# A change to a kernel

A Trainium2 kernel in raw Bass. Each change is traced through the code before it is run; then its result is given, and at the end why.

## The inputs

From the reference program:

~~~python
D_MODEL = 2048
BATCH = 1
SEQ = 256
DEPTH = 1
N_MIXERS = 4
GROUP_WIDTH = D_MODEL // N_MIXERS
N_HEADS_GLA = 4
N_HEADS_GDN = 4
N_POOL_GROUPS = 4
N_HEADS_FOX = 4
HEAD_DIM = GROUP_WIDTH // 4
GLA_KEY_DIM = HEAD_DIM // 2
GLA_GATE_RANK = 16
GLA_GATE_TAU = 16.0
GDN_CONV = 4
POOL_WINDOWS = (2, 4, 8, 16)
POOL_GROUP_DIM = GROUP_WIDTH // N_POOL_GROUPS
CHUNK = 64
FOX_BLOCK = 128
D_FF = 256 * int(math.ceil(8 * D_MODEL / 3 / 256))
FFN_CONV = 3
EPS = 1e-6
IN_SPLITS = (
    N_HEADS_GLA * GLA_KEY_DIM,
    N_HEADS_GLA * GLA_KEY_DIM,
    GROUP_WIDTH,
    GROUP_WIDTH,
    GLA_GATE_RANK,
    3 * GROUP_WIDTH,
    GROUP_WIDTH,
    N_HEADS_GDN,
    N_HEADS_GDN,
    GROUP_WIDTH,
    GROUP_WIDTH,
    GROUP_WIDTH,
    GROUP_WIDTH,
    N_HEADS_FOX,
)
IN_WIDTH = sum(IN_SPLITS)
SPLIT_IDX = tuple(sum(IN_SPLITS[:i + 1]) for i in range(len(IN_SPLITS) - 1))
HEAD_DIM_2 = 64
NSA_HEADS = 16
NSA_KV_HEADS = 2
NSA_HPG = NSA_HEADS // NSA_KV_HEADS
NEG = -1e30
def setup_inputs(seed=0):
    out = dict(first_inputs(seed))
    for name, value in second_inputs(seed + 1).items():
        if name != "x":
            out[name + "_2"] = value
    return out
def setup_inputs(seed=0):
    import zlib
    import numpy as np
    out = dict(_drawn_inputs(seed))
    spreads = {}
    factors = {'gla_w_lr': 3.4,
     'gla_b_lr': 8.0,
     'gla_norm': 4.491,
     'gdn_a_log': 6.163,
     'gdn_norm': 5.134,
     'pool_scale': 3.726,
     'fox_f_bias': 116.848,
     'ffn_conv_b': 8.0,
     'attn_norm_2': 7.218,
     'cmp_pos_k_2': 8.0,
     'sinks_2': 38.136,
     'ffn_norm_2': 41.7,
     'final_norm_2': 22.082,
     'cmp_pos_v_2': 8.0}
    for name, (base, spread) in spreads.items():
        noise = np.random.default_rng([zlib.crc32(name.encode()), seed]).standard_normal(out[name].shape)
        drawn = base * np.exp(spread * noise) if base else spread * noise
        out[name] = jnp.asarray(drawn.astype(out[name].dtype))
    for name, factor in factors.items():
        out[name] = (out[name] * factor).astype(out[name].dtype)
    return out
~~~

## The kernel

This version passes the check below. Parts that the changes do not touch are left out, as marked.

~~~python
from contextlib import ExitStack
import concourse.bass as bass
import numpy as np
from concourse import mybir
ALU = mybir.AluOpType
ACT = mybir.ActivationFunctionType
F32 = mybir.dt.float32
I32 = mybir.dt.int32
U32 = mybir.dt.uint32
X_AXIS = mybir.AxisListType.X
P = 128
T = 256
NT = T // P
D = 2048
KT = D // P
# ... lines 16 to 19 left out
DK = 64
CH = 64
SUB = 16
# ... lines 23 to 91 left out
    at, off = {}, 0
    for name, c in cols.items():
        at[name] = (off, c.shape[1])
        off += c.shape[1]
    return at, np.concatenate([np.asarray(c, np.float32) for c in cols.values()], axis=1)
# ... lines 97 to 116 left out
        self.eng, self.at, self.own, self.n, self.turn = eng, at, own, {}, None
    def __call__(self, ins, name=None, wait=True):
# ... lines 119 to 125 left out
        self.per, self.turn, self.before = per, i, dict(self.n)
# ... lines 127 to 132 left out
def build(nc, a, out, scratch, shifted):
    ctx = ExitStack()
    sb = lambda n, s, d=F32: ctx.enter_context(nc.sbuf_tensor(n, s, d))
    sems = {}
    def sem(name):
        name = STEP_OF[name][0] if name in STEP_OF else name
        if name not in sems:
            sems[name] = ctx.enter_context(nc.semaphore(name))
        return sems[name]
    def at(name, n):
        return sem(name), n + STEP_OF[name][1] if name in STEP_OF else n
# ... lines 144 to 153 left out
    hT = sb("hT", [P, KT, T])
# ... lines 155 to 162 left out
    ps = ctx.enter_context(nc.psum_tensor("ps", [P, 8, NB], F32))
    flat_proj = proj[:].rearrange("p t n -> p (t n)")
    def carve(base, sizes):
        views, off = {}, 0
        for name, shape in sizes.items():
            n = int(np.prod(shape))
            v = base[:, off:off + n]
            if len(shape) == 2:
                v = v.rearrange("p (a b) -> p a b", b=shape[1])
            elif len(shape) == 3:
                v = v.rearrange("p (a b c) -> p a b c", b=shape[1], c=shape[2])
            views[name] = v
            off += n
        assert off <= base.shape[1], (off, base.shape)
        return views
    fox = carve(arena[:], {
        "q": (4, T), "k": (4, T), "z": (1, 8), "e": (1, 8), "l": (1, 8), "cum": (1, 8), "decay": (4, 384), "logit": (4, 384),
        "max": (1, 8), "sum": (1, 8), "rec": (1, 8), "pT": (4, 384)})
    pool = carve(hT[:].rearrange("p k t -> p (k t)"), {"u": (4, T + 16), "w": (4, T + 16), "w2": (4, T + 16), "pw": (4, P), "w_lr": (1, T)})
# ... lines 182 to 185 left out
    mod = carve(arena[:], {"ring": (4, 2, MB), "acc": (4, MB)})
    mod |= carve(arena[:, 4608:], {"late": (4, 2, MB)})
    MOD_UNITS = KT // 2
    MOD_EARLY = 10 * MOD_UNITS
    flat_hT = hT[:].rearrange("p k t -> p (k t)")
    pair_buf = lambda n: (gla["pair"][:, 0], flat_hT[:, 0:1024], gla["pair"][:, 1], flat_hT[:, 1024:2048])[n]
    pair_view = lambda n: pair_buf(n).rearrange("p (s b t) -> p s b t", s=8, b=T // SUB)
    key_blocks = lambda t, i: proj[:, t, POOL_U + 512 * i:POOL_U + 512 * (i + 1)].rearrange("p (c m) -> p c m", c=4)
    far_scratch = proj[:, :, POOL_U + 1536:POOL_U + 1920]
    far_k = lambda i: far_scratch[:, :, 32 * i * (i - 1):32 * i * (i + 1)].rearrange("p g (c s) -> p g c s", c=4)
    far_q = proj[:, :, GLA_Q:GLA_Q + 192].rearrange("p g (c b t) -> p g c b t", c=4, b=SUBS - 1)
    gate_pairs = gates[:].rearrange("p g (q b n) -> p (g q) b n", b=2, n=NB)
    w_lr = pool["w_lr"][0:16, 0, :]
    gla = carve(arena[:], {
        "q": (2, T), "k": (2, T), "gate": (4, T), "lr": (1, T), "z": (2, T), "e": (2, T), "b": (2, T), "pair": (2, 2048),
        "v": (4, 512), "att": (2, T), "qe": (2, T), "ke": (2, T), "ke_tok": (8, P), "state": (2, P)})
    TURNS = [(FOX_Q, P, 2, "act"), (FOX_Q + 256, P, 2, "act"), (FOX_K, P, 2, "vec"), (FOX_K + 256, P, 2, "vec"),
             (POOL_U, P, 2, "vec"), (POOL_U + 256, P, 2, "vec"),
             (GLA_Q, P, 2, "act"), (GLA_K, P, 2, "vec"), (GLA_G, P, 2, "act"), (GLA_G + 256, P, 2, "act"), (GLA_LR, 16, 1, "vec")]
    TURNS += [(GDN_QKV + 256 * j, P, 2, "vec") for j in range(6)] + [(GDN_G, P, 2, "act"), (GDN_G + 256, P, 2, "act")]
    FOX_T, POOL_T, GLA_T, GDN_T = 0, 4, 6, 11
    def turn_taken(g):
        who = TURNS[g][3]
        return sem("turn_" + who), sum(t[3] == who for t in TURNS[:g + 1])
    gdn = carve(arena[:], {
        "in": (12, 260), "conv": (12, T), "gate": (4, T), "sq": (8, T), "beta": (1, 8), "z": (1, 8), "e": (1, 8), "l": (1, 8), "u1": (1, 8),
        "g": (1, 8), "cum": (1, 8), "ecum": (1, 8), "fac": (2, 8), "decay": (1, 4), "state": (4, P), "new": (4, P), "u": (8, P)})
    part_y = arena[:, 11776:12800].rearrange("p (t n) -> p t n", t=NT)
    gdn |= carve(flat_proj, {"rows": (8, P), "erows": (8, P), "dT": (8, P), "LT": (8, P), "off": (8, P), "inv": (8, P), "invT": (8, P),
                             "X": (8, P), "attnT": (8, P), "wT": (8, P), "kb": (4, T)})
    gdn |= carve(hT[:].rearrange("p k t -> p (k t)"), {"k_end": (2, 8, P), "k_w": (8, P), "v_b": (8, P)})
    ffn = carve(arena[:], {"y": (1, NB), "y2": (2, NB), "gate": (4, T), "act": (2, 4, T)})
    p2 = flat_proj[:, 0:NT * W2].rearrange("p (t n) -> p t n", t=NT)
    DOWN = FF // P // SLOTS
    BRANCHES = ("slc", "win", "cmp", "ban")
    UNITS = [(t, br) for t in range(NT) for br in BRANCHES]
    NU = len(UNITS)
    at_unit = lambda i, past, u: i * NU + (past * NU + u)
    kv_head = lambda past, u: (past + u // NU) // 4
    hyb = carve(arena[:], {"bias": (32, T), "v": (3, 4, 192), "pT": (2, 4, P)})
    hyb |= carve(hT[:].rearrange("p k t -> p (k t)"), {"xk": (8, P), "kT": (6, T), "q": (2, 2, T), "hid": (2, 30), "kc": (2, 15)})
    hyb |= carve(flat_proj[:, NT * W2:], {"w1": (2, 16, P), "v_cmp": (2, 192), "q_in": (2, NT, P)})
    hyb["p"] = hyb["w1"].rearrange("p a b c -> p (a b c)")[:, 0:8 * T].rearrange("p (s h t) -> p s h t", s=4, h=2)
    hst = carve(vrows[:].rearrange("p a b -> p (a b)"), {
        "w2": (2, P), "gate": (6, 16), "least": (NU, 2), "sum": (NU, 2), "sink": (NU, 2), "esink": (NU, 2)})
    kv_twice = yT[:].rearrange("p k t -> p (k t)")[:, 0:20 * P].rearrange("p (s m) -> p s m", m=P)
    TWICE = (KC, VC, KSL, KW, KB)
    rel = sb("rel", [32, 32])
    bias_rows = arena[0:32, 4 * 3 * MB:4 * 3 * MB + 384]
    KCOL = (KSL, KW, KB)
    VCOL = (VSL, VW, VB)
    HEADS, TOP = 8, 16
    PICKS = HEADS * TOP
    SIDES = 2 * HEADS
    peer = carve(arena[:], {"q": (2, 2, T), "score": (HEADS, 2, P), "sum": (1, TOP * TOP), "hot": (TOP, TOP), "val": (2, TOP), "at_f": (2, TOP),
                            "hi_f": (1, TOP), "lo_f": (1, TOP), "e1": (1, TOP), "e2": (1, TOP)})
    later = gates[:, 0, :].rearrange("p (c n) -> p c n", n=P)
    spare = flat_proj[:, 4 * D:]
    peer |= carve(spare, {"best": (2 * HEADS, TOP), "h": (1, 2 * PICKS), "weight": (1, 2 * PICKS), "keys": (2, P), "keysT": (2, P), "h16": (1, 16), "total": (1, 2 * HEADS),
                          "at_u": (2, TOP), "pick_u": (1, TOP), "part_u": (1, TOP), "expert": (1, 2 * PICKS)})
    GS = NT * HEADS
    EARLY = 4
    U_ROW = lambda g, r: r if g == 0 else TOP * (2 * g - 1) + 2 * r
    V_ROW = lambda g, r: TOP * (2 * g + 1) + (r if g == GS - 1 else 2 * r + 1)
    def by_pe(g):
        return tuple(range(0, TOP, 2)) if g == GS - 1 else tuple(r for r in range(TOP) if r % 4 != 3)
    DIAGS = [sum(len(by_pe(i)) for i in range(g)) for g in range(GS + 1)]
    v_added = lambda g: row_free(V_ROW(g, by_pe(g)[-1]))
    diag = gates[:, 1, 0:12 * P].rearrange("p (s m) -> p s m", m=P)
    out_gain = hT[:].rearrange("p k t -> p (k t)")[:, 0:D]
    row_slots = [flat_proj[:, D * s:D * (s + 1)] for s in range(4)] + [arena[:, 4608 + D * s:4608 + D * (s + 1)] for s in range(4)]
    ROWS = len(row_slots)
    row_in = lambda n: at(f"row{n % ROWS}", 16 * (n // ROWS + 1))
# ... lines 259 to 263 left out
    def _(sp):
        def load(name, dst, src):
            sp.dma_start(dst, src).then_inc(sem(name), 16)
# ... lines 267 to 283 left out
        def stream(view, blk, n, tail, col0=0):
            with sp.Fori(0, n) as i:
                for s in range(SLOTS):
                    slot_load(view, blk * SLOTS, s, False, bass.ds(i * NB + col0, NB), NB, i * SLOTS)
            if tail:
                for s in range(SLOTS):
                    slot_load(view, (blk + n) * SLOTS, s, False, slice(n * NB + col0, n * NB + col0 + tail), tail)
# ... lines 291 to 294 left out
        def in2_loads(first, end):
            for b in range(first, end):
                w = min(NB, W2 - NB * b)
                for q in range(SLOTS):
                    slot_load(w1v["w_in_2"], (BLK["in2"] + b) * SLOTS, q, False, slice(NB * b, NB * b + w), w)
# ... lines 300 to 332 left out
        with sp.Fori(0, 11) as i:
# ... lines 334 to 337 left out
        with sp.Fori(0, DOWN) as i:
# ... lines 339 to 343 left out
        for m, name in enumerate(("cmp_w1_k_2", "cmp_w1_v_2")):
            load("cmp_w_in", hyb["w1"][:, m], a[name].rearrange("(j p) n -> p j n", p=P))
        for m, name in enumerate(("cmp_w2_k_2", "cmp_w2_v_2")):
            for c in range(2):
                load("cmp_w_in", hst["w2"][:, m, DK * c:DK * (c + 1)], a[name])
        sp.wait_ge(*at("bias_saved", 32))
        load("bias_in", hyb["bias"], bass.AP(shifted.tensor, P - 1, [[383, P], [P * 384, 32], [1, T]]))
# ... lines 351 to 357 left out
        for t in range(NT):
            for half in range(2):
                cols = slice(D // 2 * half, D // 2 * (half + 1))
# ... lines 361 to 364 left out
    def _(pool_eng):
        def mod_load(cols, j):
            pool_eng.dma_start(mod["ring"][:, j % 4], w_mod[:, 2 * j:2 * j + 2, cols]).then_inc(sem(f"mod_slot{j % 4}"), 16)
        for j in range(4):
            mod_load(slice(0, MB), j)
        pool_eng.memset(gates[:], 0.0).then_inc(sem("gates_zero"), 1)
        for j in range(4, MOD_UNITS):
            pool_eng.wait_ge(*at("mod_used", j - 3))
            mod_load(slice(0, MB), j)
        with pool_eng.Fori(1, 10) as i:
# ... lines 375 to 392 left out
        for g, win in enumerate(WINS):
            src = (pw, pw2)[g % 2]
            plink(pool_eng.tensor_tensor(src[:, g, 16:32], src[:, g, 16:32], inv[:, g, :], ALU.mult))
            plink(pool_eng.tensor_scalar(src[:, g, 32:N], src[:, g, 32:N], 1.0 / win, None, ALU.mult))
# ... lines 397 to 405 left out
        def q_in(i, past):
            for k, col in enumerate((QA, QB)):
                ins = pool_eng.tensor_copy(hyb["q_in"][:, k], p2[:, :, bass.ds(i * P + (col + P * past), P)])
            ins.then_inc(sem("q_in"), 1)
        def scaled(i, past, u):
            t, br = UNITS[u]
            n = {"cmp": (7, 15)[t]}.get(br, P * (t + 1))
            pool_eng.wait_ge(*at("att_fac", at_unit(i, past, u + 1)))
            p = hyb["p"][:, u % 4, :, 0:n]
            pool_eng.tensor_tensor(p, p, hst["sum"][:, u, :].unsqueeze(2).to_broadcast([P, 2, n]), ALU.mult).then_inc(sem("att_p"), 1)
        def head_pair(i, past, more=True):
            for u in range(NU):
                scaled(i, past, u)
                if u == 0 and more:
                    pool_eng.wait_ge(*(at("att_turned", at_unit(i, past, -3)) if past else at("q_turned", 1)))
                    q_in(i, past + 1)
        pool_eng.wait_ge(*at("kv_twice", 1))
        q_in(0, 0)
        head_pair(0, 0)
        with pool_eng.Fori(0, 6) as i:
            head_pair(i, 1)
        head_pair(0, 7, False)
# ... lines 428 to 442 left out
    def _(act):
        link = Chain(act, at, "act_chain")
# ... lines 445 to 447 left out
        def norm(n, scaled=True):
# ... lines 449 to 456 left out
            act.activation(xs[:, 1], x[:, 1], ACT.Copy, scale=stat[:, 7:8]).then_inc(sem("xs_act"), 1)
        def norm_cols(n, scale, shift):
            for g in range(0, 8, 2):
                act.wait_ge(*at("hT_turned", n * 8 + g + 1))
                for k in range(2):
                    f = 2 * g + k
                    ins = act.activation(hT[:, f, :], ps[:, g % 4, T * k:T * (k + 1)], ACT.Identity, scale=scale[:, f:f + 1],
                                         bias=shift[:, f:f + 1] if shift is not None else 0.0)
                ins.then_inc(sem("hT_act"), 1)
        def raw_cols(n, g, bank, scale):
            act.wait_ge(*at("hT_turned", 16 + 4 * (n - 2) + g + 1))
            for k in range(KS):
                f = KS * g + k
                ins = act.activation(hT[:, f, :], ps[:, bank + k // 2, T * (k % 2):T * (k % 2 + 1)], ACT.Copy, scale=scale[:, f:f + 1])
            ins.then_inc(sem("hT_act"), 1)
        def evac(blk, n, dst, tail, tiles=1, col0=0, scale=None):
            def one(turn, cols, b, w):
                act.wait_ge(*at("unit_used", turn + SLOTS * (blk + b + 1)))
                pair = 2 * (b % 2)
                if scale is None:
                    ins = act.copy(dst[:, 0:tiles, cols], ps[:, pair:pair + tiles, 0:w])
                else:
                    ins = act.activation(dst[:, 0, cols], ps[:, pair, 0:w], ACT.Copy, scale=scale)
                ins.then_inc(sem("evac_act"), 1)
            with act.Fori(0, n // 2) as i:
                for b in range(2):
                    one(i * (2 * SLOTS), bass.ds(i * (2 * NB) + b * NB + col0, NB), b, NB)
            if n % 2:
                one(0, slice((n - 1) * NB + col0, n * NB + col0), n - 1, NB)
            if tail:
                one(0, slice(n * NB + col0, n * NB + col0 + tail), n, tail)
# ... lines 488 to 493 left out
        for g in range(8):
            act.wait_ge(*at("hT_turned", g + 1))
            act.copy(hT[:, 2 * g:2 * g + 2, :], ps[:, g % 4, :].rearrange("p (k t) -> p k t", k=2)).then_inc(sem("hT_raw"), 1)
        for q in range(SLOTS):
            act.wait_ge(*at("mod_cols", q + 1))
            for f in range(KS * q, KS * q + 2):
                ins = act.activation(hT[:, f, :], hT[:, f, :], ACT.Identity, scale=mod_col[:, 16 + f:17 + f], bias=mod_col[:, f:f + 1])
# ... lines 501 to 509 left out
        def log1p_exp(n, e, out):
            act.wait_ge(*at("abs_z", n + 1))
            link(act.activation(e, e, ACT.Exp, scale=-1.0), "exp_z")
            link(act.activation(out, e, ACT.Ln, bias=1.0), "ln_z")
        act.wait_ge(*at("mod_used", MOD_EARLY))
        for j in range(2):
            act_turn(act.activation(fox["q"][:, 2 * j:2 * j + 2, :], taken(FOX_T + j).rearrange("p (h t) -> p h t", h=2), ACT.Copy, scale=HD ** -0.5))
# ... lines 517 to 527 left out
        for g in range(4):
            act.wait_ge(*at("pool_y", 1))
            act.activation(yT[:, 8 + g, :], ps[:, 5 + g // 2, T * (g % 2):T * (g % 2 + 1)], ACT.Copy, scale=vc("pool_scale", g))\
# ... lines 531 to 533 left out
        act_turn(act.activation(gla["q"], taken(GLA_T).rearrange("p (h t) -> p h t", h=2), ACT.Copy, scale=DK ** -0.5))
# ... lines 535 to 551 left out
        def head_norm(m, sq):
# ... lines 553 to 556 left out
            link(act.activation(sq, ps[:, 4:6, :].rearrange("p a b -> p (a b)"), ACT.Ln, bias=stat[:, 30:31], scale=1.0 / HD), "o_ln")
            act.activation(sq, sq, ACT.Exp, scale=-0.5).then_inc(sem("o_root"), 1)
        head_norm(0, gla["pair"].rearrange("p a b -> p (a b)")[:, 0:1024])
# ... lines 560 to 569 left out
        for i in range(12):
            ins = act.activation(gdn["conv"][:, i, :], gdn["in"][:, i, 1:T + 1], ACT.Copy, scale=vc("gdn_conv", i))
# ... lines 572 to 580 left out
        act.activation(gdn["sq"], gdn["sq"], ACT.Exp, scale=-0.5).then_inc(sem("qk_root"), 1)
# ... lines 582 to 587 left out
        for c2 in range(2):
            r = slice(CH * c2, CH * (c2 + 1))
# ... lines 590 to 593 left out
        for n in range(8):
            src = ps[:, n // 4, P * (n % 4):P * (n % 4 + 1)]
            for c2 in range(2):
                act.activation(gdn["k_end"][:, c2, n, :], src, ACT.Copy, scale=gdn["fac"][:, c2, n:n + 1])
            ins = act.activation(gdn["k_w"][:, n, :], src, ACT.Copy, scale=gsm("u1")[:, n:n + 1])
# ... lines 599 to 625 left out
        def conv_group(i):
            act.wait_ge(*at("unit_used", i * 8 + SLOTS * (BLK["up"] + 1)))
            act.wait_ge(*at("up_free", i + 1))
            for f in range(4):
                act.activation(ffn["gate"][:, f, :], ps[:, f, 0:T], ACT.Identity, scale=vcols[:, 2, bass.ds(i * 4 + f, 1)],
# ... lines 631 to 633 left out
        with act.Fori(0, 10) as i:
# ... lines 635 to 641 left out
            act.copy(ffn["act"][:, j], act_store[:, 4 * j:4 * j + 4, :]).then_inc(sem("staged"), 1)
        with act.Fori(2, DOWN - 1, 2) as i:
            for par in range(2):
                act.wait_ge(*at("unit_used", i * SLOTS + SLOTS * (BLK["down"] - 1 + par)))
                act.copy(ffn["act"][:, par], act_store[:, bass.ds(i * 4 + 4 * par, 4), :]).then_inc(sem("staged"), 1)
        act.wait_ge(*at("unit_used", SLOTS * (BLK["down"] + DOWN - 2)))
        act.copy(ffn["act"][:, 0], act_store[:, 4 * (DOWN - 1):4 * DOWN, :]).then_inc(sem("staged"), 1)
        for g in range(4):
            raw_cols(2, g, 2 * g, vc("attn_norm", 0, 16))
        act.wait_ge(*at("x_done", 5))
        norm(2, scaled=False)
        act.wait_ge(*at("x_done", 6))
        norm(3, scaled=False)
        act.wait_ge(*at("xs_vec", 3))
        evac(BLK["in2"], 6, p2, W2 - 6 * NB, scale=stat[:, 8:9])
        act.wait_ge(*at("evac_vec", EVB["out2"] + 2))
        act.wait_ge(*at("evac_act", EVB["out2"] + 2))
        for t in range(NT):
            act.activation(hst["gate"][:, 3 * t:3 * t + 3, :], p2[:, t, GATE:GATE + 48].rearrange("p (h b) -> p b h", b=3), ACT.Sigmoid)\
               .then_inc(sem("gate_sig"), 1)
        for m in range(2):
            act.wait_ge(*at("cmp_hid", m + 1))
            act.activation(hyb["hid"][:, m, :], ps[:, 2 + m, 0:30], ACT.Gelu_apprx_tanh).then_inc(sem("cmp_gelu"), 1)
        def softmax_exp(i, past, u):
            t, br = UNITS[u % NU]
            n = {"cmp": (7, 15)[t]}.get(br, P * (t + 1))
            act.wait_ge(*at("att_max", at_unit(i, past, u + 1)))
            if br == "ban":
                act.activation(hst["esink"][:, u % NU, :], hst["sink"][:, u % NU, :], ACT.Exp)
            for h in range(2):
# ... lines 672 to 695 stand in the diff
            act.wait_ge(*at("att_pv", at_unit(i, past, u + 2)))
            act.copy(yT[:, bass.ds(i + (past + 8 * k), 1), :], ps[:, 6 + k, 0:T].unsqueeze(1)).then_inc(sem("att_out"), 1)
        def head_pair(i, past, more=True):
            for u in range(NU):
                if u + 2 < NU or more:
                    softmax_exp(i, past, u + 2)
                turned_out(i, past, u, more)
# ... lines 703 to 710 stand in the diff
        act.wait_ge(*at("att_out", 17))
        act.dma_start(peer["keys"], a["peer_subkeys_2"].rearrange("s n d -> n s d")).then_inc(sem("keys_in"), 16)
        residual_evac(BLK["out2"], EVB["out2"], lambda i: raw_cols(3, i, 4 + 2 * (i % 2), vc("ffn_norm2", 0, 16)) if i < 3 else None)
        raw_cols(3, 3, 6, vc("ffn_norm2", 0, 16))
        act.wait_ge(*at("x_done", 7))
        norm(4, scaled=False)
        def best_exp(g):
            act.wait_ge(*at("best_shift", g + 1))
            w = peer["weight"][:, 0, TOP * g:TOP * (g + 1)]
            act.activation(w, w, ACT.Exp, accum_out=peer["total"][:, 0, g:g + 1]).then_inc(sem("best_exp"), 1)
        def last_norm(t):
            for half in range(2):
                cols = slice(D // 2 * half, D // 2 * (half + 1))
                act.wait_ge(*at("x_done", 8 + 2 * t + half))
                act.activation(xs[:, t, cols], x[:, t, cols], ACT.Square, accum_out=stat[:, 2 * half + t:2 * half + t + 1]).then_inc(sem("squares"), 1)
            act.wait_ge(*at("mean_sq", 6 + t))
            act.activation(stat[:, 4 + t:5 + t], stat[:, 2 + t:3 + t], ACT.Sqrt, scale=1.0 / D, bias=stat[:, 30:31]).then_inc(sem("root"), 1)
        def take_head(h):
            if h % 2:
                act.wait_ge(*at("unit_used", SLOTS * (BLK["wq"] + h // 2 + 1)))
            else:
                act.wait_ge(*at("wq_even", h // 2 + 1))
            pair = 4 + 2 * (h % 2)
            act.copy(peer["q"][:, h % 2], ps[:, pair:pair + 2, 0:T]).then_inc(sem("wq_out"), 1)
            act.wait_ge(*at("keys_scored", h + 1))
            if h == 0:
                act.wait_ge(*at("xs_scaled", 1))
            scored = ps[:, pair:pair + 2, T:2 * T].rearrange("p t (s n) -> p t s n", s=2)
            act.activation(peer["score"][:, h], scored[:, 0], ACT.Copy, scale=stat[:, 6:7]).then_inc(sem("score_out"), 1)
            act.activation(later[:, 2 * h:2 * h + 2, :], scored[:, 1], ACT.Copy, scale=stat[:, 7:8]).then_inc(sem("later_out"), 1)
# ... lines 741 to 746 left out
        for g in range(GS):
# ... lines 748 to 753 left out
            for j, r in enumerate(by_pe(g)):
                act.activation(diag[:, j, :], ident, ACT.Copy, scale=peer["weight"][:, 0, TOP * g + r:TOP * g + r + 1]).then_inc(sem("diag_out"), 1)
# ... lines 756 to 764 left out
    def _(pe):
# ... lines 766 to 772 left out
        def mod_sums(used, first, n, dst, fresh):
            pe.wait_ge(*at("mod_used", used))
            for j in range(n):
                ins = pe.matmul(dst[:, j:j + 1], flat_acc[:, P * (first + j):P * (first + j + 1)], ones[:, 0:1], start=fresh, stop=True, skip_group_check=True)
# ... lines 777 to 796 left out
        def project(lhs, blk, ev, n, tail, by_vec=True, begin=None):
# ... lines 798 to 815 left out
            if alone < n - n % 2:
                with pe.Fori(alone // 2, n // 2) as i:
# ... lines 818 to 836 left out
        for q in range(SLOTS):
# ... lines 838 to 840 left out
            for b in range(SLOTS):
                pe.wait_ge(sem(f"slot{b}"), 16 * (q + 1))
                for k in range(KS):
                    for t in range(NT):
                        ins = pe.matmul(ps[:, 2 * b + t, 0:FIRST], hT[:, KS * q + k, P * t:P * (t + 1)], ring[:, b, k, 0:FIRST],
                                        start=(q == 0 and k == 0), stop=(q == SLOTS - 1 and k == KS - 1), skip_group_check=True)
                ins.then_inc(sem("unit_used"), 1)
        project(hT, BLK["in1"] + SLOTS, EVB["in1"] + SLOTS, 7, W1 - SLOTS * FIRST - 7 * NB, by_vec=False)
# ... lines 849 to 916 left out
        def out1_unit(u, bank, start=False, stop=False):
# ... lines 918 to 942 left out
        for n in range(4):
            g, half = n // 2, n % 2
            d = pair_view(n)
            dst = ps[:, 4 + g, 0:T].rearrange("p (b t) -> p b t", t=SUB)[:, :, 8 * half:SUB]
            pe.wait_ge(*at("pair_q", n + 1))
            for s in range(8):
                key = 8 * half + s
                ins = pe.matmul(dst, tb("spread")[:, SUB - 1 - key:SUB - 1 - key + P], d[:, s], start=(key == 0), stop=(key == SUB - 1), skip_group_check=True)
# ... lines 951 to 954 left out
        for c in range(4):
            for h in range(4):
                g, r = h // 2, slice(CH * (h % 2), CH * (h % 2) + CH)
                dst = ps[:, 6 + h % 2, T * g + CH * c:T * g + CH * (c + 1)]
                ins = pe.matmul(dst, gla["v"][r, c, P * h:P * (h + 1)], gla["att"][r, g, CH * c:CH * (c + 1)],
                                start=True, stop=(c == 0), skip_group_check=True)
                if c > 0:
                    if h == 0:
                        pe.wait_ge(*at("gla_state", c))
                    ins = pe.matmul(dst, gla["state"][r, g, :], gla["qe"][r, g, CH * c:CH * (c + 1)],
# ... lines 965 to 976 left out
        head_norm(0, gla["pair"].rearrange("p a b -> p (a b)")[:, 0:1024])
# ... lines 978 to 980 left out
        tok = lambda n: slice(P * (n // 4), P * (n // 4 + 1))
# ... lines 982 to 1051 left out
        for n in range(8):
            dst = slice(P * (n % 4), P * (n % 4 + 1))
            pe.matmul(ps[:, 4 + n // 4, dst], gdn["invT"][:, n, :], gdn["v_b"][:, n, :], start=True, stop=True)
            ins = pe.matmul(ps[:, 6 + n // 4, dst], gdn["k_w"][:, n, :], gdn["invT"][:, n, :], start=True, stop=True)
# ... lines 1056 to 1059 left out
        for c in range(4):
# ... lines 1061 to 1072 left out
            for h in range(4):
                dst = ps[:, 6 + h % 2, T * (h // 2) + CH * c:T * (h // 2) + CH * (c + 1)]
                ins = pe.matmul(dst, new[:, h, :], gdn["attnT"][:, 4 * t + h, CH * c2:CH * (c2 + 1)], start=True, stop=(c == 0), skip_group_check=True)
                if c > 0:
                    ins = pe.matmul(dst, gdn["state"][:, h, :], gdn["conv"][:, h, CH * c:CH * (c + 1)], start=False, stop=True, skip_group_check=True)
# ... lines 1078 to 1090 left out
        def up_group(i, last=False):
            for m, free in enumerate(("gate_free", "up_free")):
                pe.wait_ge(sem(free), i + 1)
                for s in range(SLOTS):
# ... lines 1095 to 1097 left out
                    for k in range(KS):
                        for f in range(4):
                            ins = pe.matmul(ps[:, 4 * m + f, 0:T], ring[:, s, k, P * f:P * (f + 1)], hT[:, KS * s + k, :],
# ... lines 1101 to 1109 left out
        with pe.Fori(0, 10) as i:
# ... lines 1111 to 1124 left out
        with pe.Fori(1, DOWN - 2, 2) as i:
            down_group(i, 0, 1, False, False)
            down_group(i, 1, 0, False, False)
        down_group(0, DOWN - 2, 1, False, False)
        down_group(0, DOWN - 1, 0, False, True)
        def in2_cols(b, q):
            if b == 0:
                for g in ((0, 1), (2, 3), (), ())[q]:
                    pe.wait_ge(*at("x_done", 2 + g))
                    raw_turn(2, g, 2 * g)
                pe.wait_ge(*at("hT_act", 8 + q + 1))
        project(hT, BLK["in2"], EVB["in2"], 6, W2 - 6 * NB, begin=(2, in2_cols))
        pe.wait_ge(*at("evac_act", EVB["out2"] + 2))
        pe.wait_ge(*at("evac_vec", EVB["out2"] + 2))
        pe.wait_ge(*at("kv_twice", 1))
        for i, bank in enumerate((0, 1, 4, 5, 6)):
            for g in range(2):
                for t in range(NT):
                    ins = pe.transpose(ps[:, bank, T * g + P * t:T * g + P * (t + 1)], kv_twice[:, 4 * i + 2 * t + g, :], ident)
            ins.then_inc(sem("kv_turned"), 1)
        pe.wait_ge(*at("cmp_w_in", 16 * 6))
        for m in range(2):
            pe.wait_ge(*at("xk", 4 * m + 4))
            for j in range(16):
                half, c = j // 8, 8 * (j // 8) + j % 8
                ins = pe.matmul(ps[:, 2 + m, 0:30], hyb["w1"][:, m, j, :], hyb["xk"][:, 4 * half + 2 * m:4 * half + 2 * m + 2, c:c + 113:8], start=(j == 0), stop=(j == 15))
            ins.then_inc(sem("cmp_hid"), 1)
        pe.wait_ge(*at("cmp_gelu", 2))
        pe.matmul(ps[:, 0, 0:30], hst["w2"][:, 0, :], hyb["hid"][:, 0, :], start=True, stop=True)
        for g in range(2):
# ... lines 1155 to 1177 stand in the diff
            return ins
        def turn_p(i, past, u, more):
            t, br = UNITS[u]
            if past or u >= 2:
                pe.wait_ge(*at("att_pT", at_unit(i, past, u)))
            if more and u in (2, 3):
                if u == 2:
                    pe.wait_ge(*at("q_in", i + (past + 2)))
                turn_q(u - 2)
            pe.wait_ge(*at("att_p", at_unit(i, past, u + 1)))
            for h in range(2):
                for k in range(1 if br == "cmp" else t + 1):
                    n = (7, 15)[t] if br == "cmp" else P
                    q = h if br == "cmp" else (t + 1) * h + k
                    ins = pe.transpose(ps[0:n, 4 + u % 2, P * q:P * (q + 1)], hyb["p"][:, u % 4, h, P * k:P * k + n], ident)
            ins.then_inc(sem("att_turned"), 1)
        def values(i, past, u):
            t, br = UNITS[u]
            g = past // 4
            pe.wait_ge(*at("att_pT", at_unit(i, past, u + 2)))
            if u == 0:
                pe.wait_ge(*at("att_out", i * 2 + 2 * past if past else 1))
            if u == 3:
                pe.wait_ge(*at("att_out", i * 2 + (2 * past + 1)))
            dst = ps[:, 7 if br == "ban" else 6, P * t:P * (t + 1)]
            for h in range(2):
                cols = slice(DK * (1 - h), DK * (1 - h) + P)
                for k in range(1 if br == "cmp" else t + 1):
                    first = br in ("slc", "ban") and h == 0 and k == 0
                    if br == "cmp":
                        n = (7, 15)[t]
                        v, w = hyb["v_cmp"][0:n, g, cols], hyb["pT"][0:n, u % 2, h, :]
                    else:
                        v, w = hyb["v"][:, ("slc", "win", "ban").index(br), 2 * k + g, cols], hyb["pT"][:, u % 2, (t + 1) * h + k, :]
                    ins = pe.matmul(dst, v, w, start=first, stop=(br in ("cmp", "ban") and h == 1 and (br == "cmp" or k == t)))
# ... lines 1213 to 1221 stand in the diff
                    values(i, past - 1, NU - 1)
        pe.wait_ge(*at("q_in", 1))
        for k in range(2):
# ... lines 1225 to 1240 stand in the diff
            pe.wait_ge(*at("added", 4 + g + 1))
            if g >= 2:
                pe.wait_ge(*at("hT_act", 12 + g - 1))
            raw_turn(3, g, 4 + 2 * (g % 2))
        def out2_cols(b, q):
            if b and q == 1:
                peer_cols(b - 1)
        project(yT, BLK["out2"], EVB["out2"], 4, 0, begin=(4, out2_cols))
        def score_head(h):
            pe.wait_ge(*at("wq_out", h + 1))
            for t in range(NT):
                for side in range(2):
                    ins = pe.matmul(ps[:, 4 + 2 * (h % 2) + t, T + P * side:T + P * (side + 1)], peer["q"][:, h % 2, side, P * t:P * (t + 1)], peer["keysT"][:, side, :],
                                    start=True, stop=True)
            ins.then_inc(sem("keys_scored"), 1)
        def ask_head(h, more):
            if h == 1:
                pe.wait_ge(*at("hT_act", 16))
                pe.wait_ge(*at("keys_in", 16))
                pe.wait_ge(*at("evac_act", EVB["out2"] + 2 + 3))
                for side in range(2):
                    ins = pe.transpose(ps[:, 0, P * side:P * (side + 1)], peer["keys"][:, side, :], ident)
                ins.then_inc(sem("keys_turned"), 1)
                pe.wait_ge(*at("keys_out", 1))
            if h >= 2:
                pe.wait_ge(*at("wq_out", h - 1))
                pe.wait_ge(*at("later_out", h - 1))
            for s in range(SLOTS):
                if h == 0:
                    if s == 2:
# ... lines 1271 to 1274 left out
                for k in range(KS):
                    for f in range(2):
                        col = P * (2 * (h % 2) + f)
                        ins = pe.matmul(ps[:, 4 + 2 * (h % 2) + f, 0:T], ring[:, s, k, col:col + P], hT[:, KS * s + k, :],
# ... lines 1279 to 1285 left out
            if not more:
# ... lines 1287 to 1305 left out
    def _(vec):
        link = Chain(vec, at, "vec_chain")
# ... lines 1308 to 1321 left out
        def norm_cols(n, scale, shift):
            for g in range(1, 8, 2):
                vec.wait_ge(*at("hT_turned", n * 8 + g + 1))
                for k in range(2):
                    f = 2 * g + k
                    bank = ps[:, g % 4, T * k:T * (k + 1)]
                    if shift is not None:
                        ins = vec.tensor_scalar(hT[:, f, :], bank, scale[:, f:f + 1], shift[:, f:f + 1], ALU.mult, ALU.add)
                    else:
                        ins = vec.tensor_scalar(hT[:, f, :], bank, scale[:, f:f + 1], None, ALU.mult)
                ins.then_inc(sem("hT_vec"), 1)
        def evac(blk, n, dst, tail, scale):
            def one(turn, cols, b, w):
                vec.wait_ge(*at("unit_used", turn + SLOTS * (blk + b + 1)))
                vec.tensor_scalar(dst[:, 1, cols], ps[:, 2 * (b % 2) + 1, 0:w], scale, None, ALU.mult).then_inc(sem("evac_vec"), 1)
            with vec.Fori(0, n // 2) as i:
                for b in range(2):
                    one(i * (2 * SLOTS), bass.ds(i * (2 * NB) + b * NB, NB), b, NB)
            if n % 2:
                one(0, slice((n - 1) * NB, n * NB), n - 1, NB)
            if tail:
                one(0, slice(n * NB, n * NB + tail), n, tail)
# ... lines 1344 to 1355 left out
        def mod_blocks(first, n, dst, off, fresh):
            with vec.Fori(0, n) as i:
                link.begin(i, vec_chain=MOD_UNITS, mod_used=MOD_UNITS)
                for j in range(MOD_UNITS):
                    mod_unit(first, j, dst[:, bass.ds(i * MB + off, MB)], fresh, "ring", i * 32)
# ... lines 1361 to 1366 left out
        for q in range(SLOTS):
            ks = slice(KS * q, KS * (q + 1))
# ... lines 1369 to 1382 left out
            for f in range(KS * q + 2, KS * q + 4):
                ins = vec.tensor_scalar(hT[:, f, :], hT[:, f, :], mod_col[:, 16 + f:17 + f], mod_col[:, f:f + 1], ALU.mult, ALU.add)
# ... lines 1385 to 1396 left out
        link(vec.scalar_tensor_tensor(out=fox["e"], in0=fox["z"], scalar=-1.0, in1=fox["z"], op0=ALU.mult, op1=ALU.max), "abs_z")
# ... lines 1398 to 1403 left out
        link(vec.scalar_tensor_tensor(out=fox["z"], in0=fox["z"], scalar=0.0, in1=fox["l"], op0=ALU.min, op1=ALU.subtract), "fox_lf")
# ... lines 1405 to 1408 left out
        for b in range(2):
            rows = ps[:, 5 + b, :].rearrange("p (h t k) -> p h t k", h=2, t=2)
            hh = slice(2 * b, 2 * b + 2)
# ... lines 1412 to 1414 left out
        for h in range(4):
            bank = (4, 7)[h % 2]
            vec.wait_ge(*at("fox_score", h + 1))
            for t in range(NT):
                r = slice((0, P)[t], (P, 3 * P)[t])
# ... lines 1420 to 1429 left out
        for t in range(NT):
            r = slice((0, P)[t], (P, 3 * P)[t])
# ... lines 1432 to 1444 left out
        link(vec.scalar_tensor_tensor(out=gla["e"], in0=gla["z"], scalar=-1.0, in1=gla["z"], op0=ALU.mult, op1=ALU.max), "abs_z")
        vec.wait_ge(*at("ln_z", 2))
        link(vec.scalar_tensor_tensor(out=gla["z"], in0=gla["z"], scalar=0.0, in1=gla["e"], op0=ALU.min, op1=ALU.subtract))
# ... lines 1448 to 1462 left out
        def pair(n):
# ... lines 1464 to 1470 left out
        def pair_diff(n):
            d, late, early = pair(n)
# ... lines 1473 to 1485 left out
        for i in range(1, SUBS):
            for h in range(2):
                r = slice(CH * h, CH * (h + 1))
# ... lines 1489 to 1494 left out
        for n in range(4):
            d, late, early = pair(n)
# ... lines 1497 to 1509 left out
        for c in range(3):
            vec.wait_ge(*at("gla_dstate", c + 1))
            for h in range(4):
                g, r = h // 2, slice(CH * (h % 2), CH * (h % 2) + CH)
# ... lines 1514 to 1527 left out
        head_norm(0, gla["pair"].rearrange("p a b -> p (a b)")[:, 0:1024], gla["gate"], "gla_norm", 0)
# ... lines 1529 to 1534 left out
        link(vec.scalar_tensor_tensor(out=gdn["e"], in0=gdn["z"], scalar=-1.0, in1=gdn["z"], op0=ALU.mult, op1=ALU.max), "abs_z")
# ... lines 1536 to 1544 left out
        link(vec.scalar_tensor_tensor(out=gdn["z"], in0=gdn["z"], scalar=0.0, in1=gdn["g"], op0=ALU.max, op1=ALU.add))
        vec.wait_ge(*at("gdn_alog", 1))
        link(vec.scalar_tensor_tensor(out=by_tile(gsm("g")), in0=by_tile(gsm("z")), scalar=-1.0,
                                      in1=gdn["decay"].to_broadcast([P, NT, 4]), op0=ALU.mult, op1=ALU.mult), "gdn_g")
# ... lines 1549 to 1554 left out
        def out1_part(i, units, bank, name):
            vec.wait_ge(*at("unit_used", SLOTS * BLK["out1"] + units))
            r = slice(NB * i, NB * (i + 1))
# ... lines 1558 to 1568 left out
        link(vec.scalar_tensor_tensor(out=q4, in0=q4, scalar=HD ** -0.5, in1=gdn["sq"][:, 0:4, :], op0=ALU.mult, op1=ALU.mult), "qk_norm")
# ... lines 1570 to 1580 left out
        for c2 in range(2):
            r = slice(CH * c2, CH * (c2 + 1))
# ... lines 1583 to 1590 left out
        for j in range(2):
            r = slice(NB * j, NB * (j + 1))
# ... lines 1593 to 1603 left out
        for t in range(2):
            r = slice(P * t, P * (t + 1))
            link(vec.tensor_tensor(gdn["conv"][:, 0:4, r], gdn["conv"][:, 0:4, r], gdn["erows"][:, 4 * t:4 * t + 4, :], ALU.mult), "q_decayed")
        link(vec.tensor_tensor(gdn["off"], gdn["LT"], wide(f"level{LEVELS[1]}"), ALU.mult), "inv_off")
        for lv in range(1, len(LEVELS)):
# ... lines 1609 to 1612 left out
            for j in range(2):
                r = slice(NB * j, NB * (j + 1))
# ... lines 1615 to 1643 left out
        def residual_add(blk, ev, gate):
            for i in range(4):
                c, end = (OUT1_LAST[i][0], OUT1_LAST[i][2]) if gate is not None else (i, SLOTS * (i + 1))
                r = slice(NB * c, NB * (c + 1))
# ... lines 1648 to 1665 left out
        def conv_group(i, past=0):
# ... lines 1667 to 1683 left out
        with vec.Fori(0, 7) as i:
            link.begin(i, vec_chain=1, gate_free=1, up_free=1)
            conv_group(i, 4)
        link.end(7)
        link(vec.tensor_tensor(vc("attn_norm", 0, 16), vc("attn_norm", 0, 16), vc("norm_final", 0, 16), ALU.mult))
        vec.wait_ge(*at("gate_out", 4))
        vec.wait_ge(*at("unit_used", SLOTS * (BLK["down"] + DOWN)))
        for n in range(4):
            r = slice(NB * n, NB * (n + 1))
            for t in range(NT):
                ins = vec.tensor_tensor(ffn["y2"][:, t, :], ps[:, 2 * n + t, :], gates[:, 1, r], ALU.mult)
            link(ins)
            link(vec.tensor_tensor(x[:, :, r], x[:, :, r], ffn["y2"], ALU.add), "x_done")
        norm(2, scaled=False)
        vec.tensor_copy(stat[:, 8:10], stat[:, 6:8])
        vec.wait_ge(*at("norm_in", 16))
        vec.wait_ge(*at("hT_turned", 20))
        for t in range(NT):
            ins = vec.scalar_tensor_tensor(out=x[:, t], in0=x[:, t], scalar=stat[:, 6 + t:7 + t], in1=gates[:, 0, :], op0=ALU.mult, op1=ALU.mult)
        link(ins, "x_done")
        norm(3, scaled=False)
        vec.tensor_tensor(stat[:, 8:10], stat[:, 8:10], stat[:, 6:8], ALU.mult).then_inc(sem("xs_vec"), 1)
        vec.wait_ge(*at("xs_vec", 3))
        evac(BLK["in2"], 6, p2, W2 - 6 * NB, stat[:, 9:10])
        for k, name in enumerate(("att_exp", "att_turned", "att_pT", "att_pv", "att_out")):
            vec.memset(stat[:, 17 + k:18 + k], 0.0).then_inc(sem(name), 1)
        vec.wait_ge(*at("evac_act", EVB["out2"] + 2))
        vec.wait_ge(*at("evac_vec", EVB["out2"] + 2))
        for i, col in enumerate(TWICE):
            for t in range(NT):
                src = p2[:, t, col:col + 2 * DK].rearrange("p (g d) -> p g d", g=2).unsqueeze(2).to_broadcast([P, 2, 2, DK])
# ... lines 1715 to 1722 stand in the diff
        link(ins)
        for m in range(2):
            vec.wait_ge(*at("kv_turned", m + 1))
            src = ps[:, m, :].rearrange("p (g b j o) -> p (g b) j o", g=2, j=8, o=2)
            for half in range(2):
                dst = hyb["xk"][:, 4 * half + 2 * m:4 * half + 2 * m + 2, :].rearrange("p g (b j) -> p (g b) j", j=8)
                pos = vc(("pos_k", "pos_v")[m], 8 * half, 8).unsqueeze(1).to_broadcast([P, 32, 8])
                for o, r in enumerate((slice(0, DK), slice(DK, P))):
                    link(vec.tensor_tensor(dst[r], src[r, :, :, o], pos[r], ALU.add), "xk")
        for kind in range(3):
            vec.wait_ge(*at("kv_turned", kind + 3))
            ins = vec.tensor_copy(hyb["kT"][:, 2 * kind:2 * kind + 2, :], ps[:, 4 + kind, :].rearrange("p (g t) -> p g t", g=2))
        vec.wait_ge(*at("cmp_kv", 1))
        vec.tensor_copy(hyb["kc"], ps[:, 0, 0:30].rearrange("p (g c) -> p g c", g=2))
        link(vec.tensor_copy(hyb["v_cmp"][0:NCMP, :, DK:2 * DK], ps[0:NCMP, 1, 0:P].rearrange("p (g d) -> p g d", g=2)), "kv_out")
        vec.wait_ge(*at("gate_sig", 2))
        for t in range(NT):
            link(vec.tensor_scalar(hst["gate"][:, 3 * t, :], hst["gate"][:, 3 * t, :], tb("cmp_valid")[:, t:t + 1], None, ALU.mult))
        def row_max(i, past, u):
            t, br = UNITS[u % NU]
            n = {"cmp": (7, 15)[t]}.get(br, P * (t + 1))
            vec.wait_ge(*at("att_score", at_unit(i, past, u + 1)))
            m = hst["least"][:, u % NU, :]
            off = P * (1 - t)
            cols = slice(off + 31, T, 16) if br == "cmp" else slice(off, off + n)
            bias = hyb["bias"][:, bass.ds(i * 2 + (2 * (past + u // NU) + (16 if br == "ban" else 0)), 2), cols]
            scores = ps[:, u % 4, :].rearrange("p (h k) -> p h k", h=2)[:, :, 0:n]
            link(vec.scalar_tensor_tensor(out=scores, in0=scores, scalar=-1.0, in1=bias, op0=ALU.mult, op1=ALU.add))
            if br == "ban":
                sink = small[:, bass.ds(i * 2 + (2 * (past + u // NU) + 12), 2)]
                link(vec.tensor_reduce(m, scores, X_AXIS, ALU.min))
                link(vec.scalar_tensor_tensor(out=m, in0=sink, scalar=-1.0, in1=m, op0=ALU.mult, op1=ALU.min))
                link(vec.tensor_tensor(hst["sink"][:, u % NU, :], m, sink, ALU.add), "att_max")
            else:
                link(vec.tensor_reduce(m, scores, X_AXIS, ALU.min), "att_max")
        def weigh(i, past, u):
            t, br = UNITS[u]
            vec.wait_ge(*at("att_exp", at_unit(i, past, u + 2)))
            s = hst["sum"][:, u, :]
            if br == "ban":
                link(vec.tensor_tensor(s, s, hst["esink"][:, u, :], ALU.add))
                link(vec.reciprocal(s, s), "att_fac", wait=False)
            else:
                gate = hst["gate"][:, 3 * t + ("cmp", "slc", "win").index(br), bass.ds(i * 2 + 2 * past, 2)]
                link(vec.reciprocal(s, s))
                link(vec.tensor_tensor(s, s, gate, ALU.mult), "att_fac", wait=False)
        nb = UNITS.count((0, "ban")) + UNITS.count((1, "ban"))
        def head_pair(i, past, more=True):
            for u in range(NU):
                weigh(i, past, u)
                if u + 3 < NU or more:
                    row_max(i, past, u + 3)
# ... lines 1775 to 1777 left out
        head_pair(0, 0)
        with vec.Fori(0, 6) as i:
            link.begin(i, vec_chain=NU + 2 * nb + nb + (NU - nb), att_max=NU, att_fac=NU)
            head_pair(i, 1)
        link.end(6)
        head_pair(0, 7, False)
# ... lines 1784 to 1792 left out
        def top16(n, scores, values, places):
            for half in range(2):
                r = slice(8 * half, 8 * half + 8)
# ... lines 1796 to 1805 left out
        def choose_sides(g):
            t, h = g // HEADS, g % HEADS
            vec.wait_ge(*at("later_out" if t else "score_out", h + 1))
            scores = peer["score"][:, h] if t == 0 else later[:, 2 * h:2 * h + 2, :]
# ... lines 1810 to 1848 left out
        def join(t):
            vec.wait_ge(*v_added(HEADS * (t + 1) - 1))
            for half in range(2):
                cols = slice(D // 2 * half, D // 2 * (half + 1))
# ... lines 1853 to 1856 left out
        def last_norm(t):
# ... lines 1858 to 1860 left out
            for half in range(2):
                cols = slice(D // 2 * half, D // 2 * (half + 1))
# ... lines 1863 to 1924 left out
~~~

## The check

Each version is built for the chip and then run in the instruction-level simulator with its race detector on. The run must end, and the outputs must be finite and agree with the reference within bounds. A version can fail by a data race, a semaphore race, a deadlock, NaN or inf, wrong values, a read of memory that it has not written, or a refusal by the build. The simulator fills memory that was never written with NaN and refuses most reads of bytes that still belong to an earlier tile.

## Change 1, to the kernel above

~~~diff
--- before.py
+++ after.py
@@ -672,24 +672,20 @@
                 ins = act.activation(hyb["p"][:, u % 4, h, 0:n], ps[:, u % 4, T * h:T * h + n], ACT.Exp, bias=hst["least"][:, u % NU, h:h + 1], scale=-1.0,
                                      accum_out=hst["sum"][:, u % NU, h:h + 1])
             ins.then_inc(sem("att_exp"), 1)
-        def q_out(k):
-            for h in range(2):
-                r = slice(DK * h, DK * (h + 1))
-                ins = act.activation(hyb["q"][r, k, h, :], ps[r, 4 + k, T:2 * T], ACT.Copy, scale=DK ** -0.5)
-            ins.then_inc(sem("q_out"), 1)
+        def q_out(pair, k):
+            act.activation(hyb["q"][:, pair % 2, k, :], ps[:, 4 + k, T:2 * T], ACT.Copy, scale=DK ** -0.5).then_inc(sem("q_out"), 1)
         def turned_out(i, past, u, more):
             t, br = UNITS[u]
             act.wait_ge(*at("att_turned", at_unit(i, past, u + 2)))
             if more and u in (2, 3):
-                q_out(u - 2)
+                q_out(past + 1, u - 2)
             if past or u >= 2:
                 act.wait_ge(*at("att_pv", at_unit(i, past, u)))
             r, n = {"cmp": ((7, 15)[t], 2)}.get(br, (P, 2 * (t + 1)))
             act.copy(hyb["pT"][0:r, u % 2, 0:n, :], ps[0:r, 4 + u % 2, 0:P * n].rearrange("p (a b) -> p a b", b=P)).then_inc(sem("att_pT"), 1)
-        act.wait_ge(*at("q_zero", 1))
         act.wait_ge(*at("q_turned", 1))
         for k in range(2):
-            q_out(k)
+            q_out(0, k)
         for u in range(2):
             softmax_exp(0, 0, u)
         def attended(i, past, k, u):
@@ -703,8 +699,9 @@
                 if u < 2 and past:
                     attended(i, past - 1, u, NU - 2 + u)
         head_pair(0, 0)
-        with act.Fori(0, 6) as i:
+        with act.Fori(0, 6, 2) as i:
             head_pair(i, 1)
+            head_pair(i, 2)
         head_pair(0, 7, False)
         for k in range(2):
             attended(0, 7, k, NU - 2 + k)
@@ -1155,23 +1152,28 @@
             ins = pe.matmul(ps[0:NCMP, 1, DK * g:DK * (g + 1)], hyb["hid"][:, 1, NCMP * g:NCMP * (g + 1)], hst["w2"][:, 1, 0:DK], start=True, stop=True)
         ins.then_inc(sem("cmp_kv"), 1)
         pe.wait_ge(*at("kv_out", 1))
-        def score(i, past, u):
+        def score(i, past, u, h, second):
             t, br = UNITS[u % NU]
             g = kv_head(past, u)
-            if past or u >= 4:
+            if not second and (past or u >= 4):
                 pe.wait_ge(*at("att_exp", at_unit(i, past, u - 2)))
-            if u in (NU, NU + 3):
+            if not second and u in (NU, NU + 3):
                 pe.wait_ge(*at("q_out", i * 2 + (2 * past + 3 + u // (NU + 3))))
-            for h in range(2):
-                if br == "cmp":
-                    n = (7, 15)[t]
-                    keys = hyb["kc"][:, g, 0:n]
-                else:
-                    n = P * (t + 1)
-                    keys = hyb["kT"][:, 2 * ("slc", "win", "ban").index(br) + g, 0:n]
-                dst = ps[:, u % 4, T * h:T * h + n]
-                ins = pe.matmul(dst, hyb["q"][:, int(br == "ban"), h, P * t:P * (t + 1)], keys, start=True, stop=True)
-            ins.then_inc(sem("att_score"), 1)
+            if br == "cmp":
+                n = (7, 15)[t]
+                keys = hyb["kc"][:, g, 0:n]
+            else:
+                n = P * (t + 1)
+                keys = hyb["kT"][:, 2 * ("slc", "win", "ban").index(br) + g, 0:n]
+            r = slice(DK * h, DK * (h + 1))
+            ins = pe.matmul(ps[:, u % 4, T * h:T * h + n], hyb["q"][r, (past + u // NU) % 2, int(br == "ban"), P * t:P * (t + 1)], keys[r], start=True, stop=True)
+            if second:
+                ins.then_inc(sem("att_score"), 1)
+            return ins
+        def half_scores(i, past, u, n):
+            for v, h in (((u, 0), (u + 1, 1)), ((u, 1), (u + 1, 0)))[n]:
+                ins = score(i, past, v, h, n)
+            return ins
         def turn_q(k):
             for t in range(NT):
                 ins = pe.transpose(ps[:, 4 + k, T + P * t:T + P * (t + 1)], hyb["q_in"][:, k, t, :], ident)
@@ -1213,9 +1215,13 @@
             ins.then_inc(sem("att_pv"), 1)
         def head_pair(i, past, more=True):
             for u in range(NU):
-                if u + 4 < NU or more:
-                    score(i, past, u + 4)
+                ahead = u % 2 and (u + 3 < NU or more)
+                if ahead:
+                    half_scores(i, past, u + 3, 0).then_inc(sem("first_half"), 1)
                 turn_p(i, past, u, more)
+                if ahead:
+                    pe.wait_ge(*at("first_half", i * 4 + (4 * past + u // 2 + 3)))
+                    half_scores(i, past, u + 3, 1)
                 if u:
                     values(i, past, u - 1)
                 elif past:
@@ -1225,16 +1231,12 @@
             ins = turn_q(k)
         ins.then_inc(sem("q_turned"), 1)
         pe.wait_ge(*at("q_out", 2))
-        for u in range(4):
-            score(0, 0, u)
-        head_pair(0, 0)
-        with pe.Fori(0, 2) as i:
-            head_pair(i, 1)
-        head_pair(0, 3)
-        head_pair(0, 4)
-        with pe.Fori(0, 2) as i:
-            head_pair(i, 5)
-        head_pair(0, 7, False)
+        for u in (0, 2):
+            half_scores(0, 0, u, 0).then_inc(sem("first_half"), 1)
+            pe.wait_ge(*at("first_half", u // 2 + 1))
+            half_scores(0, 0, u, 1)
+        for pair in range(8):
+            head_pair(0, pair, pair < 7)
         values(0, 7, NU - 1)
         pe.wait_ge(*at("att_out", 17))
         def peer_cols(g):
@@ -1715,8 +1717,7 @@
                 ins = vec.tensor_copy(kv_twice[:, 4 * i + 2 * t:4 * i + 2 * t + 2, :].rearrange("p g (c d) -> p g c d", c=2), src)
         link(ins, "kv_twice")
         vec.memset(hyb["v"], 0.0)
-        vec.memset(hyb["v_cmp"], 0.0)
-        link(vec.memset(hyb["q"], 0.0), "q_zero")
+        link(vec.memset(hyb["v_cmp"], 0.0))
         for kind in range(3):
             for t in range(NT):
                 ins = vec.tensor_copy(hyb["v"][:, kind, 2 * t:2 * t + 2, DK:2 * DK], p2[:, t, VCOL[kind]:VCOL[kind] + 2 * DK].rearrange("p (g d) -> p g d", g=2))
~~~

### Trace

**Step 1. The diff in order.**
- ACT `q_out(pair, k)`: one 128-partition copy from `ps[:, 4+k, T:2T]` into `hyb["q"][:, pair % 2, k]`, one `q_out` increment. The middle index was the head and is now k.
- `turned_out` passes `past + 1`. The `q_zero` wait goes.
- ACT loop: `Fori(0, 6, 2)` with `head_pair(i, 1)` and `head_pair(i, 2)`.
- PE `score(..., h, second)`: one 64-row matmul. `half_scores` handles two units; new semaphore `first_half`.
- PE `head_pair`: scores go out at odd u. The pairs are unrolled 0 to 7.
- DVE: the memset of `hyb["q"]` and its `q_zero` go; the `v_cmp` memset is linked.

**Step 2. Operands and values.** NU is 8: units 0–3 are t=0 slc, win, cmp, ban; units 4–7 are t=1. Transposing `q_in` puts head 0 in partitions 0–63 and head 1 in 64–127. The old code kept zeros in the other half. With `r = slice(DK*h, DK*(h+1))` both operands start at partition 0 or 64, which are legal row positions. Do the keys exist in both halves? `kv_twice` is broadcast as `[P, 2, 2, DK]`, so after its transpose `kT` holds each key twice. `kc` comes from `w2`, loaded for c=0 and c=1, so it is doubled too. The sum over 64 rows equals the old sum over 128 with zeros. `hyb["q"]` keeps its shape (2, 2, T).

**Step 3. Never-written bytes after the memset is removed.** `q_out` writes all 128 partitions and T columns for its slot. Pair 0, k=0 and 1, are written before PE's `q_out` 2 wait. No stale half is read.

**Step 4. Waits that went with `q_zero`.** The hT area of q was last used by the in2 projection. ACT writes q after `q_turned`, which PE increments after that projection and after `kv_out`, itself late on DVE. So the write is still ordered. On DVE, `link(vec.memset(hyb["v_cmp"], 0.0))` comes after the v memset, and the copies into v follow it. The body of `Chain` is left out; the loop total `NU + 2*nb + nb + (NU-nb)` shows that unnamed, waiting links count on `vec_chain`. Whether `STEP_OF` holds `q_zero` is also left out. The printed code needs nothing further from it.

**Step 5. Row tiles in one bank.** The Trainium skill's PSUM page says that two TensorE writes from different row tiles of one tiling mode into one bank and quadrant collide. First half for u=4: (4, h0) writes bank 0 and (5, h1) bank 1. Second half: (4, h1) bank 0 and (5, h0) bank 1. Can (4, h1) meet (4, h0)? Between them stands `pe.wait_ge(first_half)`, whose increment rides on (5, h1). It is attached to an engine instruction, and the TensorE page says that matmuls complete in program order even across tiles, so (4, h0) has ended too. `start=True` in the second matmul clears bits but not head 0's data, and neither matmul accumulates.

**Step 6. Counts of `first_half`.** Prologue: u=0 gives 1, u=2 gives 2, awaited as `u // 2 + 1` = 1, 2. Pair 0: u=1 waits 0+0+3=3, u=3 waits 4, u=5 waits 5, u=7 waits 6. Pair 1, u=1: 4+3=7. Pair 7: u=1 waits 31 and u=3 waits 32; at u=5, 8<8 is false and `more` is false, so nothing is issued. Two prologue increments, 28 in pairs 0–6 and 2 in pair 7 give 32. Only PE increments and waits on it.

**Step 7. `att_score` counts.** Only second halves increment: (u, h1) gives unit u, then (u+1, h0) unit u+1. DVE waits `at_unit(u+1)`, so unit 4 needs 5. Its first half is already complete. While DVE touches bank 0, PE may write bank 1, another bank.

**Step 8. Bank reuse.** Unit 4 waits `att_exp` 2, meaning the initial 1 plus unit 0. Unit 5 waits 3. Both waits occur in the first half, so they cover the second. A completed exp also follows DVE's read and write of that bank. In the prologue, banks 0 and 1 are protected by `kv_out`, banks 2 and 3 by `cmp_gelu` 2.

**Step 9. Query buffer.** Does ACT overwrite a query still needed? At u=2 of pair p, ACT writes slot (p+1)%2 while PE still has units 6 and 7 of pair p to score from slot p%2. The slots differ. The overwritten slot was last read by pair p−1's units 6 and 7, issued at PE u=3 of pair p−1, well before `att_turned` of pair p's unit 2. Parity in the ACT loop: i is 0, 2, 4, so Python's past 1 and 2 give slots 0 and 1 for real pairs 2/3, 4/5, 6/7. Prologue slot 0 and pair 0's slot 1 agree. PE reads `(past + u // NU) % 2`; unit 8 of pair 0 reads slot 1.

**Step 10. `q_out` waits.** Unit 8 of pair 0 waits 3, unit 11 waits 4. Unit 11 first runs as (11, h1) in the first half at u=7, so the wait is present. Pair 6: 15 and 16; total increments 2+14=16.

**Step 11. Could the later score issue deadlock?** DVE does `weigh(u)`, then `row_max(u+3)`. Even u=2: unit 5 was issued at PE u=1. Odd u=3: the second half of units 6 and 7 follows `turn_p(3)`, which needs `weigh(3)`, already ahead of `row_max(6)` on DVE. PE's wait at u=3 needs exp 3. ACT issues that at its u=1, before `turned_out(1)`; it needs `att_max` of unit 3, from DVE u=0. At u=5 exp 5 needs `turned_out(2)`: `att_turned` of unit 2 and `values(0)`, issued at PE u=2 and u=1. At u=7 exp 7 needs `turned_out(4)`: `values(2)`, issued at u=3. Next pair, u=1: exp 9 of the previous numbering needs `turned_out(6)` and score 9, issued at PE u=5. No cycle. In pair 7, units 4–7 are issued at u=1 and 3.

**Step 12. Banks 4 and 5, and unrolling.** `turn_q` stays at u=2, 3, where pT uses only columns below 256. `turn_p(4)` waits `att_pT` 4, after ACT's q read. The unrolled PE has i=0 everywhere; `kv_head(3, 8)` is 1 and `values` uses past//4, the same split as before.

**Step 13. Weighing.** No printed line gives a fault. The riskiest new access is (u, h1) writing the bank that (u, h0) wrote from another row tile; `pe.wait_ge(*at("first_half", ...))` closes it. Residual doubt lies in the unseen `STEP_OF` table and in how the detector treats completion across row tiles. The forecast is a pass.

Verdict before the run: it passes the check (chance of passing: 84 in 100).

### Result

The version passed the check. It also gave the right result on a Trainium2 chip.

## Why change 1 passed

A near version failed with a data race:

~~~text
PsumBankConflict: PSUM bank conflict (core 0): DVE READ(ps) and the earlier PE WRITE(ps) both use PSUM bank 0, partitions 0-31, and nothing orders them: the earlier instruction is PE instruction #3197 and engine DVE is only synchronized with PE instructions through #3196.
Prior Instruction I-5910 :  PE Matmult out=[dt.float32@ps_set+256:[[4096, 128], [1, 128]]] in=[dt.float32@hT_set+263168:[[4096, 64], [1, 128]], dt.float32@hT_set+264704:[[4096, 64], [1, 128]]] start_tensor_calc=True stop_tensor_calc=True tile_size=(64, 128) tile_position=(64, 0)  update:S[att_score]++1
[cut]
~~~

From that version to this one (the hunks that bear on the fault; 6 others are left out):

~~~diff
--- before.py
+++ after.py
@@ -1166,10 +1167,10 @@
                 keys = hyb["kT"][:, 2 * ("slc", "win", "ban").index(br) + g, 0:n]
             r = slice(DK * h, DK * (h + 1))
-            ins = pe.matmul(ps[:, u % 4, T * h:T * h + n], hyb["q"][r, int(br == "ban"), P * t:P * (t + 1)], keys[r], start=True, stop=True)
+            ins = pe.matmul(ps[:, u % 4, T * h:T * h + n], hyb["q"][r, (past + u // NU) % 2, int(br == "ban"), P * t:P * (t + 1)], keys[r], start=True, stop=True)
             if second:
                 ins.then_inc(sem("att_score"), 1)
             return ins
         def half_scores(i, past, u, n):
-            for v, h in (((u, 0), (u + 1, 1)), ((u + 1, 0), (u, 1)))[n]:
+            for v, h in (((u, 0), (u + 1, 1)), ((u, 1), (u + 1, 0)))[n]:
                 ins = score(i, past, v, h, n)
             return ins
~~~

The easiest place to break is the hand-over of a score bank to DVE. `row_max` for unit u waits for `att_score` to reach `at_unit(i, past, u + 1)`, and only second-half matmuls increment it. The count names a unit only if unit u's last matmul increments first. In this version `((u, 1), (u + 1, 0))` does that: unit u's h=0 half is complete by the `first_half` wait, and its h=1 half carries the increment.

The near version had `((u + 1, 0), (u, 1))`. The first increment came from unit u+1, so DVE could read unit u's bank while `(u, 1)` still wrote it. The message fits. The prior write is a PE Matmult at `tile_position=(64, 0)`, at `ps_set+256`, with `update:S[att_score]++1`, which is head 1's half of bank 0. PE instruction #3197 is that write, while DVE is synchronized only through #3196, likely `(u + 1, 0)`. The deciding rule comes from the code's unit-numbered wait together with the message's bank rule. The PSUM page adds that two engines on one bank and quadrant need ordering.

The trace in hindsight. The forecast was right. Step 7 decided it: "(u, h1) gives unit u, then (u+1, h0) unit u+1", which is exactly the order that the near version had reversed. Step 13 named another access as riskiest, `(u, h1)` after `(u, h0)` in one bank from another row tile. The `first_half` wait closes that, but the near message does not concern it.

The `first_half` counts recompute to 2 + 28 + 2 = 32, with pair 7 waiting for 31 and 32, and the `q_out` total is 2 + 14 = 16. Step 4 rested partly on the left-out `Chain` and `STEP_OF`. The pass settles both that doubt and the one about the detector's view of row tiles, and the chip run gave the right result.

To carry over. When matmuls of two units are interleaved and the consumer waits on a unit-numbered count, check that each increment comes from that unit's own last write and in unit order. Check separately that writes from different row tiles of one tiling mode into one PSUM bank and quadrant have a completion wait or an explicit drain between them.
